# A change to a kernel

A Trainium2 kernel in Tile. Each change is traced through the code before it is run; then its result is given, and at the end why.

## The inputs

From the reference program:

~~~python
D_MODEL = 1024
BATCH = 1
SEQ = 512
DEPTH = 1
DEC_BATCH = 8
DEC_SEQ = 4
PAST_LEN = 2048
PAGE_SIZE = 128
D_ATT = D_MODEL // 2
D_SSM = D_MODEL - D_ATT
HEAD_DIM = 64
N_HEADS = D_ATT // HEAD_DIM
SSM_GROUP = 16
N_SSM_GROUPS = D_SSM // SSM_GROUP
SSM_STATE = 64
BRANCHES = ((128, 1), (512, 4), (2048, 16))
W_MAX = max(w for w, _ in BRANCHES)
N_BUCKETS = 32
MAX_DISTANCE = W_MAX
D_FF = ((8 * D_MODEL // 3 + 127) // 128) * 128
D_PLE = 256
D_IN = 3 * D_ATT + D_SSM
BLOCK_Q = 128
EPS = 1e-6
NEG = -1e30
kernel_name = 'hybrid_dilated_attn_s5_decoder_step'
_drawn_inputs = setup_inputs
def setup_inputs(seed: int = 0) -> dict:
    key = jax.random.key(seed)
    ks = iter(jax.random.split(key, 40))
    f32 = jnp.float32
    def nrm(shape, scale):
        return scale * jax.random.normal(next(ks), shape, f32)
    def gain(shape):
        return 1.0 + 0.05 * jax.random.normal(next(ks), shape, f32)
    cache_len = min(W_MAX, PAST_LEN)
    G, N, I = N_SSM_GROUPS, SSM_STATE, SSM_GROUP
    return {
        'x_prompt': nrm((BATCH, SEQ, D_MODEL), 1.0),
        'x_sample': nrm((DEC_BATCH, DEC_SEQ, D_MODEL), 1.0),
        'p_prompt': nrm((DEPTH, BATCH, SEQ, D_PLE), 1.0),
        'p_sample': nrm((DEPTH, DEC_BATCH, DEC_SEQ, D_PLE), 1.0),
        'cache_k': nrm((DEPTH, DEC_BATCH, cache_len, N_HEADS, HEAD_DIM), 1.0),
        'cache_v': nrm((DEPTH, DEC_BATCH, cache_len, N_HEADS, HEAD_DIM), 1.0),
        'state_ssm_re': nrm((DEPTH, DEC_BATCH, G, N), 0.1),
        'state_ssm_im': nrm((DEPTH, DEC_BATCH, G, N), 0.1),
        'rel_bias': nrm((N_BUCKETS, N_HEADS), 0.5),
        'w_in': nrm((DEPTH, D_MODEL, D_IN), D_MODEL ** -0.5),
        'w_out': nrm((DEPTH, D_MODEL, D_MODEL), D_MODEL ** -0.5),
        'norm_mix': gain((DEPTH, D_MODEL)),
        'norm_att_out': gain((DEPTH, D_ATT)),
        'norm_ssm_out': gain((DEPTH, D_SSM)),
        'norm_ffn': gain((DEPTH, 2, D_MODEL)),
        'ffn_w_gate': nrm((DEPTH, 2, D_MODEL, D_FF), D_MODEL ** -0.5),
        'ffn_w_up': nrm((DEPTH, 2, D_MODEL, D_FF), D_MODEL ** -0.5),
        'ffn_w_down': nrm((DEPTH, 2, D_FF, D_MODEL), D_FF ** -0.5),
        'ssm_a_re': -0.5 * jnp.exp(nrm((DEPTH, G, N), 0.02)),
        'ssm_a_im': jnp.pi * jnp.arange(N, dtype=f32)[None, None, :] + nrm((DEPTH, G, N), 0.02),
        'ssm_log_dt': jax.random.uniform(next(ks), (DEPTH, G), f32, math.log(1e-3), math.log(1e-1)),
        'ssm_b_re': nrm((DEPTH, G, N, I), (2 * I) ** -0.5),
        'ssm_b_im': nrm((DEPTH, G, N, I), (2 * I) ** -0.5),
        'ssm_c_re': nrm((DEPTH, G, I, N), (2 * N) ** -0.5),
        'ssm_c_im': nrm((DEPTH, G, I, N), (2 * N) ** -0.5),
        'ssm_d': nrm((DEPTH, D_SSM), 1.0),
        'w_glu': nrm((DEPTH, D_SSM, D_SSM), D_SSM ** -0.5),
        'b_glu': nrm((DEPTH, D_SSM), 0.01),
        'norm_ple': gain((DEPTH, D_MODEL)),
        'w_ple_gate': nrm((DEPTH, D_MODEL, D_MODEL), D_MODEL ** -0.5),
        'w_ple_proj': nrm((DEPTH, D_PLE, D_MODEL), D_PLE ** -0.5),
        'norm_final': gain((D_MODEL,)),
    }
def setup_inputs(seed=0):
    import zlib
    import numpy as np
    out = dict(_drawn_inputs(seed))
    spreads = {}
    factors = {'ssm_a_re': 17.137, 'b_glu': 24.797, 'norm_ple': 8.0}
    for name, (base, spread) in spreads.items():
        noise = np.random.default_rng([zlib.crc32(name.encode()), seed]).standard_normal(out[name].shape)
        drawn = base * np.exp(spread * noise) if base else spread * noise
        out[name] = __import__('jax').numpy.asarray(drawn.astype(out[name].dtype))
    for name, factor in factors.items():
        out[name] = (out[name] * factor).astype(out[name].dtype)
    return out
~~~

## The kernel

This version passes the check below. Parts that the changes do not touch are left out, as marked.

~~~python
import math
from contextlib import ExitStack
import numpy as np
import concourse.bass as bass
import concourse.tile as tile
from concourse import mybir
from concourse.masks import make_identity
from concourse._compat import with_exitstack
F32 = mybir.dt.float32
F32R = mybir.dt.float32r
I32 = mybir.dt.int32
AF = mybir.ActivationFunctionType
ALU = mybir.AluOpType
AX = mybir.AxisListType
P = 128
D = 1024
KB = D // P
S = 512
DB, DS = 8, 4
NS = DB * DS
NT = S + NS
HT = NT // 2
FF = 2816
FB = FF // P
DA = 512
HB = DA // P
NH, HD = 8, 64
G, N, I = 32, 64, 16
T = 8
NC = S // T
CC = NC + 2 * DB
CY = NC + DB
PAST = 2048
EPS = 1e-6
NEG = -1e30
BRANCHES = ((128, 1), (512, 4), (2048, 16))
NBUCK = 32
OHF, OHN, OHB, OHW, OHP = 0, 128, 256, 768, 896
OHC = OHP + 640
WB = 4
RB = 3
FG = (((0, 11), (11, 11)),) * 2
WK = 6
KO = [4, 5, 6, 7, 0, 1, 2, 3]
TS = True
ENG = {mybir.EngineType.SP}
MAINS = [(t[0], int(t[1])) for t in ("q0 q1 q2 q3 u0 u1 k0 u2 k1 u3 k2 v0 k3 v1 v2 v3 g0 g1 g2 g3 o0 o1 o2 o3 o4 o5 o6 o7 ").split()]
ORDER = ("SQ B M F B M F E E M E M E QR M SQ E SQ SQ M B B SQ E SQ SA SQ M B SQ SA B SA SQ SA M E SQ M E E SQ "
         "M E B SQ M K K SQ B SA SQ E M E SQ M SA SA E aq SQ M SQ SA SQ M SB E SQ SA SQ E SQ M V SQ K SQ SB SB "
         "SA SA SQ SB SB SB aq aq SB SB SQ SQ E K SB SB SB M E at M ap E M V E SQ M at V aq K SQ SQ K E O0 ap "
         "aq at SQ M O0 at G SQ ap ap G aq V E at aq aq ap O0 O0 at M E M aq ap M at E O0 at SQ aq O0 ap ap O0 "
         "B E aq O0 M E at O0 aq ap SQ O0 M SQ at B O0 ap O0 O1 X O1 O0 O0 at E O0 O1 O1 M aq O1 O1 at O1 X ap "
         "aq M E ap O1 O1 aq at aq O1 aq O1 at at O1 ap at X O1 ap ap O1 ap O1 X X E ")
MIX = {mybir.EngineType.PE, mybir.EngineType.Pool, mybir.EngineType.DVE, mybir.EngineType.Activation}
def _bucket(dist):
    exact = NBUCK // 2
    ratio = np.log(np.maximum(dist, 1) / exact) / np.log(2048 / exact)
    large = np.minimum(exact + (ratio * (NBUCK - exact)).astype(np.int64), NBUCK - 1)
    return np.where(dist < exact, dist, large)
# ... lines 60 to 90 left out
def decoder_step(ctx: ExitStack, tc: tile.TileContext, a: dict, o: list):
    nc = tc.nc
    V, A, PE, SP, Q = nc.vector, nc.scalar, nc.tensor, nc.sync, nc.gpsimd
    def dram(t, off, dims):
        return bass.AP(tensor=t.tensor, offset=t.offset + off, ap=dims)
    base = ctx.enter_context(tc.tile_pool(name="base", bufs=1))
    wpool = ctx.enter_context(tc.tile_pool(name="wpool", bufs=1))
    small = ctx.enter_context(tc.tile_pool(name="small", bufs=2))
    dpool = ctx.enter_context(tc.tile_pool(name="dpool", bufs=1, space=bass.MemoryType.DRAM))
    def sb(pool, shape, name, dt=F32, **kw):
        return pool.tile(shape, dt, name=name, **kw)
    qD = dpool.tile([NS, DA], F32, name="qD")
    btD = dpool.tile([NH, P, 641], F32, name="btD")
    rvD = dpool.tile([NH, 640], F32, name="rvD")
    pD = dpool.tile([8, P, 512], F32, name="pD")
    coD = dpool.tile([8, P, 576], F32, name="coD")
    mD = dpool.tile([P, G, P], F32, name="mD")
    tabD = dpool.tile([4, P, 512], F32, name="tabD")
# ... lines 109 to 135 left out
    def wplan(src, ks, rot=False):
        wlist.append((src, list(ks), rot))
    def wemit():
# ... lines 139 to 141 left out
        raw = wpool.tile([P, 8, P], F32, name="raw", bufs=RB)
# ... lines 143 to 147 left out
        for p in parts:
            hi = wpool.tile([P, 4, P], F32R, name="whi", bufs=WB)
            lo = wpool.tile([P, 4, P], F32R, name="wlo", bufs=WB)
# ... lines 151 to 154 left out
    def wnext():
        while wpos[0] < len(wlist) and len(wready) <= 2:
            wemit()
        return wready.pop(0)
    def mm_tile(ps, operand, ks):
        ks = list(ks)
        done = 0
        while done < len(ks):
            hi, lo, part = wnext()
            for j, k in enumerate(part):
                assert k == ks[done], (part, ks, done)
                zh, zl = operand(k)
                for n, (wt, z) in enumerate(((hi, zh), (hi, zl), (lo, zh))):
                    for h in range(2):
                        PE.matmul(ps[:, h, :HT], wt[:, j, :], z[:, h * HT:(h + 1) * HT],
                                  start=done == 0 and n == 0, stop=done == len(ks) - 1 and n == 2)
                done += 1
    def mm_pair(p0, p1, operand):
        hs_ = [wready.pop(0) for _ in range(4)]
        for hf in range(2):
            for ps, (hi, lo, part) in ((p0, hs_[hf]), (p1, hs_[2 + hf])):
                for j, k in enumerate(part):
                    zh, zl = operand(k)
                    for n, (wt, z) in enumerate(((hi, zh), (hi, zl), (lo, zh))):
                        for h in range(2):
                            PE.matmul(ps[:, h, :HT], wt[:, j, :], z[:, h * HT:(h + 1) * HT],
                                      start=hf == 0 and j == 0 and n == 0, stop=hf == 1 and j == 3 and n == 2)
    def wsrc(w, ncol, k0, nk, c0):
        return dram(w, k0 * P * ncol + c0, [[ncol, P], [P * ncol, nk], [1, P]])
    def xk(k):
        return xh[k // HB][:, k % HB, :], xl[k // HB][:, k % HB, :]
    def v2(ap):
        return ap.rearrange("p (h n) -> p h n", h=2)
    copies = []
    def cache_copies():
        n = 2044 * DA
        q = n // 4
        for b in range(DB):
            for src, dst in ((a["cache_k"], o[6]), (a["cache_v"], o[7])):
                for j in range(4):
                    e = q // 16
                    copies.append((dram(dst, b * PAST * DA + j * q, [[e, 16], [1, e]]),
                                   dram(src, (b * PAST + DS) * DA + j * q, [[e, 16], [1, e]])))
    cache_copies()
    def some_copy():
        if copies:
            d, s_ = copies.pop(0)
            SP.dma_start(d, s_)
    class Stat:
        def __init__(self, n, adders=(V,)):
            self.n = n
            self.adders = adders
            self.v = None
            self.accs = []
            self.k = 0
        def add(self, src):
            i = self.k % len(self.adders)
            self.k += 1
            if i == len(self.accs):
                self.accs.append(sb(small, [P, NT], "sacc", bufs=2))
                A.activation(self.accs[i], src, AF.Square)
            else:
                sq = tmp()
                A.activation(sq, src, AF.Square)
                self.adders[i].tensor_tensor(self.accs[i], self.accs[i], sq, ALU.add)
# ... lines 220 to 243 left out
        def __call__(self):
            if self.v is None:
                for _ in self.steps():
                    pass
            return self.v
    def rsqrt_small(m, t, y):
        V.tensor_scalar(y.bitcast(I32), m.bitcast(I32), -0.5, 1597463007.0, ALU.mult, ALU.add)
        for _ in range(3):
            V.scalar_tensor_tensor(t, y, -0.5, y, ALU.mult, ALU.mult)
            V.tensor_tensor(t, t, m, ALU.mult)
            V.scalar_tensor_tensor(y, t, 1.5, y, ALU.add, ALU.mult)
    def flat(t):
        return t.rearrange("p a b -> p (a b)")
    def split_gain(src, g, hi, lo):
        A.activation(hi, src, AF.Copy, scale=g)
        V.scalar_tensor_tensor(lo, src, g, hi.bitcast(F32), ALU.mult, ALU.subtract)
    def split(src, hi, lo):
        A.copy(hi, src)
        V.tensor_tensor(lo, src, hi.bitcast(F32), ALU.subtract)
    cur = {}
    def tmp():
        return cur["s2"].tile([P, NT], F32, name="s2", tag="s2")
    def s2(shape, name, dt=F32):
        return cur["s2"].tile(shape, dt, name=name, tag="s2")
    def psm(shape=None, name="sm"):
        return cur["sm"].tile(shape or [P, 512], F32, name=name, tag="sm")
    def psm2():
        return cur["acc"].tile([P, 2, 512], F32, name="acc", tag="acc")
    acc = psm2
    def phase(st, n_acc, n_sm, n_s2):
        cur["acc"] = st.enter_context(tc.tile_pool(name="psA", bufs=n_acc, space=bass.MemoryType.PSUM))
        cur["sm"] = st.enter_context(tc.tile_pool(name="psS", bufs=n_sm, space=bass.MemoryType.PSUM))
        cur["s2"] = st.enter_context(tc.tile_pool(name="tmps", bufs=n_s2))
    def ffn_plan(idx):
        wg, wu, wd = (a[n][0, idx] for n in ("ffn_w_gate", "ffn_w_up", "ffn_w_down"))
        for f0, nf in FG[idx]:
            for f in range(nf):
                for w in (wg, wu):
                    wplan(wsrc(w, FF, 0, KB, (f0 + f) * P), range(KB), True)
            for m in KO:
                for k0, nk in dparts(nf):
                    wplan(wsrc(wd, D, f0 + k0, nk, m * P), range(k0, k0 + nk))
    def dparts(nf):
        return [(k, min(8, nf - k)) for k in range(0, nf, 8)]
    def ffn(idx, hpool, rstd, after_x, work):
        for gi, (f0, nf) in enumerate(FG[idx]):
            hh = sb(hpool, [P, nf, NT], "hh", F32R, bufs=1)
            hl = sb(hpool, [P, nf, NT], "hl", F32R, bufs=1)
            for f in range(nf):
                pg = acc()
                if idx == 0 and gi == 0 and f == 0:
                    pu = acc()
                    mm_pair(pg, pu, xk)
# ... lines 297 to 320 left out
    def next_norm(gidx, st):
        def f(m):
            st.add(x[:, m, :])
            zh, zl = xk(m)
            split_gain(x[:, m, :], gains[:, gidx, m:m + 1], zh, zl)
        return f
# ... lines 327 to 337 left out
    PLE = [("p", 0), ("p", 1)] + [z for m in range(KB) for z in (("w", m), ("p", m + 2))][:-4] + [("w", KB - 2), ("w", KB - 1)]
# ... lines 339 to 343 left out
    def setup(pool, s4):
# ... lines 345 to 375 left out
        for h in range(NH):
            Q.dma_start(btD[h, :, 0:640], dram(rvD, h * 640, [[0, P], [1, 640]]))
            yield
        t3 = sb(pool, [16, 3, P], "t3")
# ... lines 380 to 389 left out
        def col(n=1):
            i = n_[0]
            n_[0] += n
            assert n_[0] <= 28
            return q[:, i, :] if n == 1 else q[:, i:i + n, :]
# ... lines 395 to 399 left out
        MAG = 12582912.0
# ... lines 401 to 431 left out
        A.activation(sh, zi, AF.Sin, scale=0.5)
        A.activation(ch, e1, AF.Sin, scale=-0.5, bias=halfpi)
# ... lines 434 to 447 left out
        def cmul(xr, xi, ar, ai, br, bi, t1, t2, neg_im=False):
            V.tensor_tensor(t1, ar, br, ALU.mult)
            V.tensor_tensor(t2, ai, bi, ALU.mult)
            V.tensor_tensor(xr, t1, t2, ALU.subtract)
            V.tensor_tensor(t1, ar, bi, ALU.mult)
            V.tensor_tensor(t2, ai, br, ALU.mult)
            if neg_im:
                V.scalar_tensor_tensor(xi, t1, -1.0, t2, ALU.mult, ALU.subtract)
            else:
                V.tensor_tensor(xi, t1, t2, ALU.add)
# ... lines 458 to 563 left out
        for hf in range(2):
# ... lines 565 to 606 left out
    with ExitStack() as st:
        phase(st, 3, 2, 10)
        hpool = st.enter_context(tc.tile_pool(name="hpool", bufs=1))
        spool = st.enter_context(tc.tile_pool(name="spool", bufs=1))
# ... lines 611 to 617 left out
        for hf in (1, 0):
# ... lines 619 to 635 left out
        for hf in (1, 0):
# ... lines 637 to 656 left out
        def work():
            next(gen, None)
# ... lines 659 to 664 left out
    with ExitStack() as st:
        st.enter_context(tc.manual_schedule(engines=MIX))
        phase(st, 2, 4, 5)
        big = st.enter_context(tc.tile_pool(name="big", bufs=1))
        wkp = st.enter_context(tc.tile_pool(name="wkp", bufs=WK))
        kkp = st.enter_context(tc.tile_pool(name="kkp", bufs=4))
        qbp = st.enter_context(tc.tile_pool(name="qbp", bufs=2))
        sp5 = st.enter_context(tc.tile_pool(name="sp5", bufs=8))
        wk = lambda shape, name: wkp.tile(shape, F32, name=name, tag="wk")
        s5 = lambda shape, name: sp5.tile(shape, F32, name=name, tag="s5")
        kk2 = lambda name: kkp.tile([P, 2, DA], F32, name=name, tag="kk")
# ... lines 676 to 683 left out
        def proj():
            ps = acc()
            mm_tile(ps, xk, KO)
            return ps
        rstd = st1
        def q_tile(m):
            ps = proj()
            def evac():
                V.scalar_tensor_tensor(v2(qT[:, m, :]), ps[:, :, :HT], 0.125, v2(rstd.v), ALU.mult, ALU.mult)
            return evac
        def q_rows():
            pq = psm([NS, 512])
            for m in range(4):
                PE.transpose(pq[:, m * P:(m + 1) * P], qT[:, m, S:], ident)
            qs = s2([NS, 512], "qs")
            A.copy(qs, pq)
            Q.dma_start(qD, qs)
            for e in range(2):
                pr = slice(64 * e, 64 * e + 64)
                A.copy(qbd[pr, :, :, 4 * e:4 * e + 4], qT[pr, :, S:].rearrange("p m (b t) -> p m b t", b=DB))
            yield
# ... lines 705 to 713 left out
            def evac():
                for h in range(2):
                    n0, n1 = h * HT, min((h + 1) * HT, S)
                    V.tensor_tensor(ub[:, :, n0 // T:n1 // T].rearrange("p s c -> p c s"),
                                    ps[:, h, :n1 - n0].rearrange("p (c s) -> p c s", s=T),
                                    rstd.v[:, n0:n1].rearrange("p (c s) -> p c s", s=T), ALU.mult)
                for s0, c0 in ((0, NC), (4, CY)):
                    V.tensor_tensor(ub[:, s0:s0 + 4, c0:c0 + DB].rearrange("p s c -> p c s"),
                                    ps[:, 1, S - HT:HT].rearrange("p (c s) -> p c s", s=DS),
                                    rstd.v[:, S:].rearrange("p (c s) -> p c s", s=DS), ALU.mult)
            return evac
        def s5_half(hf):
            pcs = {}
            def load_pc(qd):
                pcs[qd] = wk([P, 2, 4, 2, N], "pc")
                SP.dma_start(pcs[qd].rearrange("p i a b c -> p i (a b c)"),
                             dram(pD, 2 * (2 * hf + qd) * P * 512, [[512, P], [P * 512, 2], [1, 512]]))
            Us = {}
            def chunks_first(bl):
                U = Us[bl] = wk([CC, 8, T, I], "U")
                for sh in range(2):
                    ps = psm([CC, 4, P])
                    for kk in range(4):
                        PE.transpose(ps[:, kk, :], us[hf][:, bl, 7 - (4 * sh + kk), :], ident)
                    A.copy(U[:, :, 4 * sh:4 * sh + 4, :], ps.rearrange("c k (g i) -> c g k i", i=I))
            def rows_first(bl):
                for gh in range(2):
                    ps = psm([P, 4, CC])
                    for g in range(4):
                        PE.transpose(ps[:, g, :], Us[bl][:, 4 * gh + g].rearrange("c k i -> c (k i)"), ident[:CC, :CC])
                    A.copy(UC[:, 8 * bl + 4 * gh:8 * bl + 4 * gh + 4, :], ps)
# ... lines 745 to 748 left out
            UC = wk([P, 16, CC], "UC")
            rows_first(0)
            load_pc(0)
            chunks_first(1)
            yield
            rows_first(1)
            yield
            H = wk([P, 2, 8, CY + 2], "H")
            gs = [H[:, i, :, 1:NC + 1] for i in range(2)]
            for qd in range(2):
                c4 = 2 * hf + qd
                pss = []
                for i in range(2):
                    ps = psm([P, 4, CC])
                    pss.append(ps)
                    for r in range(4):
                        for gp in range(2):
                            PE.matmul(ps[64 * gp:64 * gp + 64, r, :], pcs[qd][:, i, r, gp, :],
                                      UC[:, 8 * qd + 2 * r + gp, :], start=True, stop=True)
                if qd == 0:
                    load_pc(1)
                r_ = slice(4 * qd, 4 * qd + 4)
                t1, t2 = s2([P, 4, NC], "rt"), s2([P, 4, NC], "rt")
                cr, ci = tab[:, 0, r_, :], tab[:, 1, r_, :]
                V.tensor_tensor(t1, pss[0][:, :, :NC], cr, ALU.mult)
                V.tensor_tensor(t2, pss[1][:, :, :NC], ci, ALU.mult)
                V.tensor_tensor(gs[0][:, r_, :], t1, t2, ALU.add)
                V.tensor_tensor(t1, pss[1][:, :, :NC], cr, ALU.mult)
                V.tensor_tensor(t2, pss[0][:, :, :NC], ci, ALU.mult)
                V.tensor_tensor(gs[1][:, r_, :], t1, t2, ALU.subtract)
                for i in range(2):
                    V.tensor_tensor(hs[:, i, :, 4 * c4:4 * c4 + 4], pss[i][:, :, CY:].rearrange("p r b -> p b r"),
                                    hA[:, i, :, 4 * c4:4 * c4 + 4], ALU.add)
                yield
            R_ = slice(8 * hf, 8 * hf + 8)
            for r in range(8):
                for i in range(2):
                    V.tensor_tensor_scan(gs[i][:, r, :], r8[:, 8 * hf + r:8 * hf + r + 1].to_broadcast([P, NC]),
                                         gs[i][:, r, :], 0.0, ALU.mult, ALU.add)
            yield
            t1, t2, t3 = (s2([P, 8, NC], "rt") for _ in range(3))
            V.tensor_tensor(t1, gs[0], tab[:, 0], ALU.mult)
            V.tensor_tensor(t2, gs[1], tab[:, 1], ALU.mult)
            V.tensor_tensor(t3, gs[0], tab[:, 1], ALU.mult)
            V.tensor_tensor(gs[0], t1, t2, ALU.subtract)
            V.tensor_tensor(t1, gs[1], tab[:, 0], ALU.mult)
            V.tensor_tensor(gs[1], t1, t3, ALU.add)
            V.tensor_copy(hfin[:, :, R_], H[:, :, :, NC])
            V.memset(H[:, :, :, 0], 0.0)
            for i in range(2):
                V.tensor_copy(H[:, i, :, NC:CY], h0[:, i, :, R_].rearrange("p b r -> p r b"))
            oms = {}
            def load_om(bl):
                prb = 2 * hf + bl
                om = wk([P, 2, 4, T * I], "om")
                for i in range(2):
                    SP.dma_start(om[:, i], coD[2 * prb + i].rearrange("p (r l) -> p r l", r=4)[:, :, I:])
                mm = wk([P, 8, P], "mm")
                SP.dma_start(f2(mm), dram(mD, prb * 8 * P, [[G * P, P], [1, 8 * P]]))
                oms[bl] = om, mm
            load_om(0)
            yield
            yss = []
            for bl in range(2):
                om, mm = oms[bl]
                ys = wk([CY, T, 8, I], "ys")
                yss.append(ys)
                pss = [psm([CY, 4, P]) for _ in range(2)]
                for r in range(4):
                    for gp in range(2):
                        PE.matmul(pss[gp][:, r, :], UC[:, 8 * bl + 2 * r + gp, 0:CY], mm[:, 2 * r + gp, :],
                                  start=True, stop=False)
                    for i in range(2):
                        for gp in range(2):
                            pr = slice(64 * gp, 64 * gp + 64)
                            PE.matmul(pss[gp][:, r, :], H[pr, i, 4 * bl + r, 0:CY], om[pr, i, r, :],
                                      start=False, stop=i == 1)
                for gp in range(2):
                    A.activation(ys.rearrange("c t (r g) o -> c g r t o", g=2)[:, gp],
                                 pss[gp].rearrange("c r (t o) -> c r t o", o=I), AF.Gelu_apprx_tanh)
                if bl == 0:
                    load_om(1)
                yield
            for bl in range(2):
                zh, zl = xh[0][:, 2 * hf + bl], xl[0][:, 2 * hf + bl]
                for th in range(2):
                    ps = psm([P, 4, CY])
                    for t in range(4):
                        PE.transpose(ps[:, t, :], yss[bl][:, 4 * th + t].rearrange("c g o -> c (g o)"), ident[:CY, :CY])
                    for c0, c1, n_, sl in ((0, S, T, slice(4 * th, 4 * th + 4)), (S, NT, DS, slice(0, 4)))[:2 - th]:
                        ch = lambda z: z[:, c0:c1].rearrange("p (c t) -> p t c", t=n_)[:, sl, :]
                        split(ps[:, :, (0 if c0 == 0 else NC):(NC if c0 == 0 else CY)], ch(zh), ch(zl))
                yield
        def k_tile(m):
            ps = proj()
            def evac():
                V.tensor_tensor(v2(kT[:, m, :]), ps[:, :, :HT], v2(rstd.v), ALU.mult)
            return evac
        def rows(src, dst):
            ps = psm([P, 4, P])
            for i in range(4):
                PE.transpose(ps[:, i, :], src[:, i * P:(i + 1) * P], ident)
            A.copy(dst, ps)
        def k_rows():
            for m in range(4):
                t_ = s2([P, 4, P], "ko")
                rows(kT[:, m, :], t_)
                SP.dma_start(dram(o[2], m * P, [[DA, P], [P * DA, 4], [1, P]]), t_)
                yield
            ps = psm([NS, 512])
            for j in range(4):
                PE.transpose(ps[:, j * P:(j + 1) * P], kT[:, j, S:], ident)
            t_ = s2([NS, 512], "ks")
            A.copy(t_, ps)
            SP.dma_start(dram(o[6], 2044 * DA, [[PAST * DA, DB], [DA, DS], [1, DA]]), t_)
            yield
            for gr in range(2):
                pw = [psm([NS, 4, 16], "pw") for _ in range(2)]
                for h in range(NH):
                    pr = slice(64 * (h % 2), 64 * (h % 2) + 64)
                    PE.matmul(pw[h % 2][:, h // 2, :], kT[pr, h // 2, S:], qT[pr, h // 2, S + 16 * gr:S + 16 * gr + 16],
                              start=True, stop=True)
                for e in range(2):
                    V.tensor_tensor(scs[gr][:NS, 3].rearrange("p b (t h) -> p (b t) h", h=NH)[:, :, e::2],
                                    pw[e].rearrange("p h t -> p t h"),
                                    bnew[:, 4 * gr:4 * gr + 4].rearrange("p b t h -> p (b t) h")[:, :, e::2], ALU.add)
            yield
        vT = {}
        def v_tile(m):
            ps = proj()
            def evac():
                vT[m] = tmp()
                V.tensor_tensor(v2(vT[m]), ps[:, :, :HT], v2(rstd.v), ALU.mult)
            return evac
        def v_rows():
            for m in range(4):
                t_ = vT.pop(m)
                rows(t_, vt[:, :, m * P:(m + 1) * P])
                ps = psm([NS, P])
                PE.transpose(ps, t_[:, S:], ident)
                A.copy(vs[:, m * P:(m + 1) * P], ps)
                if m == 3:
                    SP.dma_start(dram(o[3], 0, [[DA, P], [P * DA, 4], [1, DA]]), vt)
                    SP.dma_start(dram(o[7], 2044 * DA, [[PAST * DA, DB], [DA, DS], [1, DA]]), vs)
                yield
        att = qT
        units = [(hp, i) for hp in range(4) for i in range(4)]
        bts, Ls, pts = {}, {}, {}
        def load_bt(hp):
            for e in range(2):
                bts[hp, e] = s5([P, 512], "bt")
                Q.dma_start(bts[hp, e], dram(btD, (2 * hp + e) * P * 641 + 127, [[640, P], [1, 512]]))
        def att_q():
            load_bt(0)
            yield
            for u, (hp, i) in enumerate(units):
                w = (i + 1) * P
                pss, mns = [], []
                for e in range(2):
                    pr = slice(64 * e, 64 * e + 64)
                    ps = psm()
                    PE.matmul(ps[:, :w], qT[pr, hp, i * P:(i + 1) * P], kT[pr, hp, 0:w], start=True, stop=True)
                    pss.append(ps)
                for e in range(2):
                    Ls[u, e] = L = s5([P, 512], "L")
                    mn = sb(small, [P, 4], "mn", bufs=4)
                    mns.append(mn)
                    V.tensor_tensor_reduce(L[:, :w], pss[e][:, :w], bts[hp, e][:, 512 - w:], -1.0, 3e38, ALU.add,
                                           ALU.min, mn[:, 0:1])
                    A.activation(L[:, :w], L[:, :w], AF.Exp, scale=-1.0, bias=mn[:, 0:1], accum_out=mn[:, 1:2])
                for e in range(2):
                    V.reciprocal(mns[e][:, 2:3], mns[e][:, 1:2])
                    A.activation(Ls[u, e][:, :w], Ls[u, e][:, :w], AF.Copy, scale=mns[e][:, 2:3])
                if i == 3 and hp < 3:
                    load_bt(hp + 1)
                yield
        def att_t():
            for u, (hp, i) in enumerate(units):
                w = (i + 1) * P
                if i < 2:
                    ps = psm([P, 2, 256])
                    for e in range(2):
                        L = Ls.pop((u, e))
                        for j in range(i + 1):
                            PE.transpose(ps[:, e, j * P:(j + 1) * P], L[:, j * P:(j + 1) * P], ident)
                    pt = s5([P, 2, 256], "pt")
                    A.copy(pt[:, :, :w], ps[:, :, :w])
                    pts[u] = [pt[:, e, :] for e in range(2)]
                else:
                    pts[u] = []
                    for e in range(2):
                        L = Ls.pop((u, e))
                        ps = psm()
                        for j in range(i + 1):
                            PE.transpose(ps[:, j * P:(j + 1) * P], L[:, j * P:(j + 1) * P], ident)
                        pt = s5([P, 512], "pt")
                        A.copy(pt[:, :w], ps[:, :w])
                        pts[u].append(pt)
                yield
        def att_p():
            for u, (hp, i) in enumerate(units):
                pt = pts.pop(u)
                po = psm([P, P], "po")
                for j in range(i + 1):
                    for e in range(2):
                        h = 2 * hp + e
                        PE.matmul(po[64 * e:64 * e + 64, :], vt[:, j, h * HD:(h + 1) * HD],
                                  pt[e][:, j * P:(j + 1) * P], start=j == 0, stop=j == i)
                A.copy(att[:, hp, i * P:(i + 1) * P], po)
                yield
        ck, cv = a["cache_k"], a["cache_v"]
        KD = 3
        def k_load(b, jp, f):
            t_ = kk2("kk")
            r0, step = ((2 * jp, 16), (1536 + 2 * jp, 4))[f]
            Q.dma_start(f2(t_), dram(ck, (b * PAST + r0) * DA, [[step * DA, P], [1, 2 * DA]]))
            return t_
        def sample_scores():
            todo = [(b, jp, f) for b in range(DB) for jp in range(2) for f in range(2)]
            ld, qbs = {}, {}
            def load(n):
                if n < len(todo):
                    ld[n] = k_load(*todo[n])
            def load_q(n):
                if 2 * n < len(todo):
                    b, jp, _ = todo[2 * n]
                    qbs[n] = qbp.tile([P, 2, DA], F32, name="qb", tag="qb")
                    Q.dma_start(f2(qbs[n]), dram(qD, (b * DS + 2 * jp) * DA, [[0, P], [1, 2 * DA]]))
            for n in range(KD):
                load(n)
            yield
            load_q(0)
            yield
            for n, (b, jp, f) in enumerate(todo):
                if f == 0:
                    load_q(n // 2 + 1)
                load(n + KD)
                t_ = ld.pop(n)
                V.tensor_tensor(t_, t_, qbs[n // 2], ALU.mult)
                V.tensor_reduce(scs[b // 4][:, f, b % 4, 16 * jp:16 * jp + 16], t_.rearrange("p f (h d) -> p (f h) d", d=HD),
                                AX.X, ALU.add)
                yield
        def sample_b1():
            kb = {}
            def load(b):
                if b < DB:
                    kb[b] = s5([P, 512], "kb1")
                    Q.dma_start(kb[b], dram(ck, (b * PAST + 1920) * DA, [[DA, P], [1, DA]]))
            load(0)
            yield
            prev = None
            for b in range(DB + 1):
                if prev is not None:
                    bp, kt1 = prev
                    pb1 = psm([P, NH, DS], "pb1")
                    for m in range(4):
                        PE.matmul(pb1[:, 2 * m:2 * m + 2, :], kt1[:, m, :], qbd[:, m, bp, :], start=True, stop=True)
                    V.tensor_tensor(scs[bp // 4][:, 2, bp % 4].rearrange("p (t h) -> p t h", h=NH),
                                    pb1.rearrange("p h t -> p t h"), bb1, ALU.add)
                if b < DB:
                    ps = psm()
                    kb1 = kb.pop(b)
                    for m in range(4):
                        PE.transpose(ps[:, m * P:(m + 1) * P], kb1[:, m * P:(m + 1) * P], ident)
                    load(b + 1)
                    kt1 = s5([P, 4, P], "kt1")
                    A.copy(kt1, ps.rearrange("p (m k) -> p m k", m=4))
                    prev = b, kt1
                yield
        def sample_out(gr):
            sc = scs[gr]
            s3 = lambda i, n=P: sc[:n, i].rearrange("p b (t h) -> p (b t) h", h=NH)
            bq = lambda t: t[:, None, :].to_broadcast([P, 16, NH])
            fs = lambda i, n=P: sc[:n, i].rearrange("p b x -> p (b x)")
            V.tensor_tensor(s3(0), s3(0), bq(bfar), ALU.add)
            V.tensor_tensor(s3(1), s3(1), bq(bnear), ALU.add)
            mx = s2([P, P], "mx")
            V.tensor_tensor(mx, fs(1), fs(2), ALU.max)
            V.tensor_tensor(mx, mx, fs(0), ALU.max)
            V.tensor_tensor(mx[:NS], mx[:NS], fs(3, NS), ALU.max)
            yield
            ps = psm()
            PE.transpose(ps[:, :P], mx, ident)
            m1 = sb(small, [P, 4], "m1", bufs=2)
            V.tensor_reduce(m1[:, 0:1], ps[:, :P], AX.X, ALU.max)
            dg = sb(small, [P, P], "diag", bufs=2)
            V.tensor_scalar(dg, ident, m1[:, 0:1], None, ALU.mult)
            yield
            pm = psm()
            PE.matmul(pm[:, :P], ones, dg, start=True, stop=True)
            for i, n_ in ((0, P), (1, P), (2, P), (3, NS)):
                V.tensor_tensor(fs(i, n_), fs(i, n_), pm[:n_, :P], ALU.subtract)
            pz = wk([P, 2, 4, 160], "pz")
            pz = [pz[:, i] for i in range(2)]
            dv = lambda t: t.rearrange("p b (t x) -> p b t x", x=40)[:, :, :, 0:8]
            s4v = lambda i, n=P: sc[:n, i].rearrange("p b (t h) -> p b t h", h=NH)
            for i in range(2):
                V.memset(pz[i], 0.0)
                A.activation(dv(pz[i]), s4v(i), AF.Exp)
            A.activation(fs(2), fs(2), AF.Exp)
            A.activation(fs(3, NS), fs(3, NS), AF.Exp)
            yield
            su = s2([P, 4, 4, 8], "su")
            V.tensor_tensor(su, s4v(2), dv(pz[1]), ALU.add)
            V.tensor_tensor(su, su, dv(pz[0]), ALU.add)
            V.tensor_tensor(su[:NS], su[:NS], s4v(3, NS), ALU.add)
            order = [None] + [(j, f) for j in range(DS) for f in range(2)]
            vld = {}
            def load(n):
                if n < len(order):
                    r0, step = (1920, 1) if n == 0 else ((order[n][0], 16), (1536 + order[n][0], 4))[order[n][1]]
                    vld[n] = [wk([P, 2, DA], "vv") for _ in range(2)]
                    for e in range(2):
                        Q.dma_start(vld[n][e], dram(cv, ((4 * gr + 2 * e) * PAST + r0) * DA,
                                                    [[step * DA, P], [PAST * DA, 2], [1, DA]]))
            load(0)
            yield
            ps = psm()
            PE.matmul(ps[:, 0:1], su.rearrange("p b t h -> p (b t h)"), ones[:, 0:1], start=True, stop=True)
            V.reciprocal(m1[:, 1:2], ps[:, 0:1])
            po = psm([P, 512], "po")
            for n, jf in enumerate(order):
                load(n + 1)
                v_ = vld.pop(n)
                for b in range(4):
                    lt = sc[:, 2, b] if n == 0 else pz[jf[1]][:, b, 32 * jf[0]:32 * jf[0] + 32]
                    PE.matmul(po[32 * b:32 * b + 32, :], lt, v_[b // 2][:, b % 2, :], start=n == 0, stop=n == len(order) - 1)
                if n == 0:
                    for b in range(4):
                        PE.matmul(po[32 * b:32 * b + 32, :], sc[:NS, 3, b], vs, start=False, stop=False)
                yield
            rv = s2([P, NH, HD], "rvv")
            V.scalar_tensor_tensor(rv, po.rearrange("p (h d) -> p h d", d=HD), m1[:, 1:2],
                                   sel_h[:, :, None].to_broadcast([P, NH, HD]), ALU.mult, ALU.mult)
            yield
            pf = psm([P, 4, 16], "pf")
            for m in range(4):
                PE.matmul(pf[:, m, :], rv[:, 2 * m:2 * m + 2, :].rearrange("p h d -> p (h d)"), sel_t, start=True, stop=True)
            V.tensor_copy(att[:, :, S + 16 * gr:S + 16 * gr + 16], pf)
            yield
        ssm_st, att_st = Stat(DA, (Q,)), Stat(DA)
        att_st.accs.append(sb(small, [P, NT], "sacc", bufs=2))
        att_sq = att_st.accs[0][:, :S]
        rs = {1: ssm_st, 0: att_st}
        def glu(m):
            ps = acc()
            mm_tile(ps, lambda k: (xh[0][:, k, :], xl[0][:, k, :]), range(4))
            def evac():
                sg = tmp()
                A.activation(v2(sg), ps[:, :, :HT], AF.Sigmoid, bias=bglu[:, m:m + 1])
                z = tmp()
                V.tensor_tensor(z, xh[0][:, m, :].bitcast(F32), xl[0][:, m, :].bitcast(F32), ALU.add)
                V.tensor_tensor(sg, sg, z, ALU.mult)
                ssm_st.add(sg)
                split_gain(sg, gains[:, 4, 4 + m:5 + m], xh[1][:, m, :], xl[1][:, m, :])
            return evac
        def out_tile(half, m, oh, ol):
            ps = acc()
            mm_tile(ps, lambda k: (oh[:, k, :], ol[:, k, :]), range(4))
            def evac():
                t_ = tmp()
                V.tensor_tensor(v2(t_), ps[:, :, :HT], v2(rs[half].v), ALU.mult)
                V.tensor_tensor(x[:, m, :], x[:, m, :], t_, ALU.add)
            return evac
        def att_split():
            for m in range(4):
                sq = att_sq if m == 0 else tmp()[:, :S]
                A.activation(sq, att[:, m, :S], AF.Square)
                if m:
                    V.tensor_tensor(att_sq, att_sq, sq, ALU.add)
                split_gain(att[:, m, :S], gains[:, 4, m:m + 1], xh[0][:, m, :S], xl[0][:, m, :S])
                yield
            sq = s2([P, 4, NS], "sqs")
            A.activation(sq, att[:, :, S:], AF.Square)
            V.tensor_reduce(att_st.accs[0][:, S:], sq.rearrange("p m t -> p t m"), AX.X, ALU.add)
            t_ = s2([P, 4, NS], "ats")
            V.tensor_tensor(t_, att[:, :, S:], gains[:, 4, 0:4][:, :, None].to_broadcast([P, 4, NS]), ALU.mult)
            split(t_, xh[0][:, :, S:], xl[0][:, :, S:])
            yield
        evs = []
        make = {"q": q_tile, "u": u_tile, "k": k_tile, "v": v_tile, "g": glu,
                "o": lambda m: out_tile(1, m, xh[1], xl[1])}
        def mains():
            for c, m in MAINS:
                evs.append(make[c](m))
                yield
        def evacs():
            n = 0
            while True:
                evs[n]()
                n += 1
                yield
        gens = {"M": mains(), "E": evacs(), "F": rstd.steps(), "G": rs[1].steps(), "QR": q_rows(), "SQ": sample_scores(),
                "B": sample_b1(), "SA": s5_half(0), "SB": s5_half(1), "K": k_rows(), "V": v_rows(),
                "aq": att_q(), "at": att_t(), "ap": att_p(), "O0": sample_out(0), "O1": sample_out(1), "X": att_split()}
        total = {"M": len(MAINS), "E": len(MAINS), "F": 2, "G": 2, "QR": 1, "SQ": 34, "B": DB + 2, "SA": 11, "SB": 11,
                 "K": 6, "V": 4, "aq": 17, "at": 16, "ap": 16, "O0": 15, "O1": 15, "X": 5}
        count = dict.fromkeys(gens, 0)
        pos = {c: max(i for i, z in enumerate(MAINS) if z[0] == c) + 1 for c in "qukvgo"}
        at_ = {z: i + 1 for i, z in enumerate(MAINS)}
        n_in = max(pos[c] for c in "qukv")
        def need(t, n):
            if t == "M":
                r = [("E", n - 1)]
                if MAINS[n][0] == "g":
                    r += [("SA", 11), ("SB", 11)]
                if MAINS[n][0] == "o":
                    r += [("E", pos["g"])]
                return r
            if t == "E":
                return [("M", n + 1), ("G" if MAINS[n][0] == "o" else "F", 2)]
            if t == "F":
                return [("M", 1)]
            if t == "G":
                return [("E", pos["g"])]
            if t == "QR":
                return [("E", pos["q"])]
            if t == "SQ":
                return [("QR", 1)] if n else []
            if t == "B":
                return [("QR", 1)] if n > 1 else []
            if t in ("SA", "SB"):
                hf = t == "SB"
                return [("E", at_["u", 2 * hf + 1])] + ([("SA", 9)] if hf and n == 1 else []) + ([("M", n_in)] if n > 8 else [])
            if t == "K":
                return [("E", at_["k", n])] if n < 4 else [("E", max(pos["k"], pos["q"]))]
            if t == "V":
                return [("E", at_["v", n])]
            if t == "aq":
                hp = (n - 1) // 4
                return [("E", max(at_["q", hp], at_["k", hp]))] if n else []
            if t == "at":
                return [("aq", n + 2)]
            if t == "ap":
                return [("at", n + 1), ("V", n // 4 + 1)]
            if t == "O0":
                return [("SQ", 18), ("B", 6), ("K", 6)] + ([("V", 4)] if n > 3 else [])
            if t == "O1":
                return [("SQ", 34), ("B", 10), ("K", 6)] + ([("O0", 15), ("V", 4)] if n > 1 else [])
            if t == "X":
                return [("E", pos["g"])] + ([("ap", 4 * n + 4)] if n < 4 else [("O0", 15), ("O1", 15)])
        def do(t):
            if count[t] >= total[t]:
                return
            for z, c in need(t, count[t]):
                while count[z] < c:
                    do(z)
            count[t] += 1
            next(gens[t])
        for t in ORDER.split():
            do(t)
        for t in total:
            while count[t] < total[t]:
                do(t)
        ps = psm()
        PE.transpose(ps[:32, :P], hfin.rearrange("p i r -> p (i r)"), ident)
        for i in range(2):
            PE.transpose(ps[:, P * (i + 1):P * (i + 2)], hs[:, i].rearrange("p b r -> p (b r)"), ident)
        so = s2([P, 3 * P], "so")
        A.copy(so[:32, :P], ps[:32, :P])
        A.copy(so[:, P:], ps[:, P:3 * P])
        for i in range(2):
            SP.dma_start(dram(o[4 + i], 0, [[P, 16], [1, P]]), so[16 * i:16 * i + 16, :P])
            SP.dma_start(dram(o[8 + i], 0, [[P, P], [1, P]]), so[:, P * (i + 1):P * (i + 2)])
    with ExitStack() as st:
        phase(st, 3, 2, 8)
        st3 = Stat(D)
        alt = st.enter_context(tc.tile_pool(name="alt", bufs=1))
        gfin = sb(alt, [P, D], "gfin")
        pT = [sb(alt, [P, 2, NT], f"pT{i}", F32R) for i in range(2)]
        ah, al = xh[0], xl[0]
        xh[0] = sb(alt, [P, HB, NT], "xh2", F32R)
        xl[0] = sb(alt, [P, HB, NT], "xl2", F32R)
        with ExitStack() as st_h:
            hpool = st_h.enter_context(tc.tile_pool(name="hpool2", bufs=1))
            f = next_norm(1, st2)
            evs = []
            for n, m in enumerate(KO):
                evs.append(out_tile(0, m, ah, al))
                if n == 0:
                    for _ in rs[0].steps():
                        pass
                evs[n]()
                f(m)
            prep = p_rows()
            ffn(1, hpool, st2, next_norm(3, st3), lambda: next(prep, None))
        while copies:
            some_copy()
        for _ in prep:
            pass
        fin = st.enter_context(tc.tile_pool(name="fin", bufs=1))
        xo = sb(fin, [P, 5, D], "xo")
        ssq = sb(fin, [P, 5, KB], "ssq")
        V.memset(ssq, 0.0)
        ppt = {}
        def ple_proj(m):
            pp = acc()
            mm_tile(pp, lambda k: (pT[0][:, k, :], pT[1][:, k, :]), range(2))
            ppt[m] = s2([P, NT], "pp")
            A.copy(v2(ppt[m]), pp[:, :, :HT])
        def ple_out(m, ps, c0, n):
            c = slice(c0, c0 + n)
            g1 = s2([P, n], "g1")
            V.tensor_tensor(g1, ps, st3()[:, c], ALU.mult)
            A.activation(g1, g1, AF.Sigmoid)
            V.tensor_tensor(g1, ppt[m][:, c], g1, ALU.mult)
            V.tensor_tensor(x[:, m, c], x[:, m, c], g1, ALU.add)
        def rows_out(m, i0, i1):
            gb = gfin[:, m * P:(m + 1) * P]
            n = min(i1, 4) - i0
            ps = psm([P, 4, P])
            for i in range(i0, min(i1, 4)):
                PE.transpose(ps[:, i - i0, :], x[:, m, i * P:(i + 1) * P], ident)
            sq = s2([P, P], "sq")
            for i in range(i0, min(i1, 4)):
                A.activation(sq, ps[:, i - i0, :], AF.Square, accum_out=ssq[:, i, m:m + 1])
            V.tensor_tensor(xo[:, i0:i0 + n, m * P:(m + 1) * P], ps[:, :n], gb[:, None, :].to_broadcast([P, n, P]), ALU.mult)
            if i1 == 5:
                ps5 = psm()
                PE.transpose(ps5[:NS, :P], x[:, m, S:], ident)
                A.activation(sq[:NS], ps5[:NS, :P], AF.Square, accum_out=ssq[:NS, 4, m:m + 1])
                V.tensor_tensor(xo[:NS, 4, m * P:(m + 1) * P], ps5[:NS, :P], gb[:NS], ALU.mult)
        def finish(i0, i1):
            ms = sb(small, [P, 3, 5], "ms")
            n = i1 - i0
            V.tensor_reduce(ms[:, 1, :n], ssq[:, i0:i1], AX.X, ALU.add)
            V.tensor_scalar(ms[:, 0, :n], ms[:, 1, :n], 1.0 / D, EPS, ALU.mult, ALU.add)
            rsqrt_small(ms[:, 0, :n], ms[:, 1, :n], ms[:, 2, :n])
            for i in range(i0, i1):
                w = P if i < 4 else NS
                r_ = ms[:w, 2, i - i0:i - i0 + 1]
                A.activation(xo[:w, i, :512], xo[:w, i, :512], AF.Copy, scale=r_)
                V.tensor_scalar(xo[:w, i, 512:], xo[:w, i, 512:], r_, None, ALU.mult)
                dst = o[0] if i < 4 else o[1]
                SP.dma_start(dram(dst, i * P * D if i < 4 else 0, [[D, w], [1, D]]), xo[:w, i, :])
        ple_proj(0)
        ple_proj(1)
        for m in range(KB - 2):
            pg = acc()
            mm_tile(pg, xk, KO)
            for h in range(2):
                ple_out(m, pg[:, h, :HT], h * HT, HT)
            rows_out(m, 0, 5)
            ple_proj(m + 2)
        hs_ = [wnext() for _ in range(4)]
        pgs = [acc() for _ in range(2)]
        for h, (c0, n, i0, i1) in enumerate(((0, 256, 0, 2), (256, 288, 2, 5))):
            for m in (KB - 2, KB - 1):
                ps = pgs[m - KB + 2][:, h, :n]
                for q, (hi, lo, part) in enumerate(hs_[2 * (m - KB + 2):2 * (m - KB + 2) + 2]):
                    for j, k in enumerate(part):
                        zh, zl = xk(k)
                        for e, (wt, z) in enumerate(((hi, zh), (hi, zl), (lo, zh))):
                            PE.matmul(ps, wt[:, j, :], z[:, c0:c0 + n], start=q == 0 and j == 0 and e == 0,
                                      stop=q == 1 and j == len(part) - 1 and e == 2)
                ple_out(m, ps, c0, n)
                rows_out(m, i0, i1)
            finish(i0, i1)
_INS = ['x_prompt', 'x_sample', 'p_prompt', 'p_sample', 'cache_k', 'cache_v', 'state_ssm_re', 'state_ssm_im',
        'rel_bias', 'w_in', 'w_out', 'norm_mix', 'norm_att_out', 'norm_ssm_out', 'norm_ffn', 'ffn_w_gate',
        'ffn_w_up', 'ffn_w_down', 'ssm_a_re', 'ssm_a_im', 'ssm_log_dt', 'ssm_b_re', 'ssm_b_im', 'ssm_c_re',
        'ssm_c_im', 'ssm_d', 'w_glu', 'b_glu', 'norm_ple', 'w_ple_gate', 'w_ple_proj', 'norm_final']
_OUTS = [(1, 512, 1024), (8, 4, 1024), (1, 1, 512, 8, 64), (1, 1, 512, 8, 64), (1, 1, 32, 64), (1, 1, 32, 64),
         (1, 8, 2048, 8, 64), (1, 8, 2048, 8, 64), (1, 8, 32, 64), (1, 8, 32, 64)]
def run_tile(nc, args, outs):
    with tile.TileContext(nc, schedule_with_timeline_sim=TS) as tc:
        with tc.manual_schedule(engines=ENG):
            decoder_step(tc, args, outs)
def kernel(**inputs):
    from concourse.bass_utils import run_bass_kernel_spmd as _run
    import concourse.bacc as _bacc
    nc = _bacc.Bacc("TRN2", target_bir_lowering=False, num_devices=1)
    arrays, args = {}, {}
    given = {name: np.ascontiguousarray(inputs[name]) for name in _INS}
    given["const_oh"], given["const_bm"] = _shape_constants()
    for name, v in given.items():
        arrays[f"in_{name}_dram"] = v
        args[name] = nc.dram_tensor(f"in_{name}_dram", v.shape, mybir.dt.from_np(v.dtype), kind="ExternalInput").ap()
    outs = [nc.dram_tensor(f"out_{i}_dram", s, F32, kind="ExternalOutput").ap() for i, s in enumerate(_OUTS)]
# ... lines 1328 to 1331 left out
~~~

## The check

Each version is built for the chip and then run in the instruction-level simulator with its race detector on. The run must end, and the outputs must be finite and agree with the reference within bounds. A version can fail by a data race, a semaphore race, a deadlock, NaN or inf, wrong values, a read of memory that it has not written, or a refusal by the build. The simulator fills memory that was never written with NaN and refuses most reads of bytes that still belong to an earlier tile. Tile gives a tile its slot at its first write; tiles of one tag take their slots in the order in which the code first writes them, while other ready work may be reordered; a deadlock over slots is found when the kernel is built.

## Change 1, to the kernel above

~~~diff
--- before.py
+++ after.py
@@ -1169,7 +1169,7 @@
                 return [("QR", 1)] if n > 1 else []
             if t in ("SA", "SB"):
                 hf = t == "SB"
-                return [("E", at_["u", 2 * hf + 1])] + ([("SA", 9)] if hf and n == 1 else []) + ([("M", n_in)] if n > 8 else [])
+                return [("E", at_["u", 2 * hf + 1])] + ([("SA", 9)] if hf and n <= 1 else []) + ([("M", n_in)] if n > 8 else [])
             if t == "K":
                 return [("E", at_["k", n])] if n < 4 else [("E", max(pos["k"], pos["q"]))]
             if t == "V":
~~~

### Trace

1. The single hunk is in `need`: for SB, `("SA", 9)` changes from `n == 1` to `n <= 1`. It directly touches no buffer, bank, shape or index. It can move when steps are emitted by `do`, and so the order in which tiles of tags `wk`, `s2`, `sm` and `acc` are first written.

2. Could the new need recurse without end? SA steps 0 to 8 require only `("E", at_["u", 1])`, which is E 6, and the `n > 8` term is not reached. Nothing there asks for SB, so recursion ends.

3. Counts at the first `SB` in ORDER. MAINS numbers: q0-q3 are 1-4, u0 5, u1 6, k0 7, u2 8, k1 9, u3 10, k2 11, v0 12, k3 13, v1 14, v2 15, v3 16, g0 17. Walking ORDER gives, before that `SB`: M 15, E 13, SA 8, K 2, aq 1, SQ 18, V 0. Before the change SB step 0 ran with SA at 8. Now SA step 8 is forced first, giving SA 9, then SB 1.

4. The following tokens are `E SQ SA SQ E SQ M V`.
 - `E` gives E 14, so v1 is evacuated.
 - `SA` was step 8; now it is step 9, and `n > 8` needs M `n_in`, which is 16. M step 15 (v3) needs E 14, present, so M becomes 16 here. SA becomes 10.
 - `E` gives E 15, so v2 is evacuated.
 - `M` was v3; now it is step 16, g0. `MAINS[n][0] == "g"` adds `("SA", 11), ("SB", 11)`.
 So SA step 10 and all of SB steps 1 to 10 are emitted at this token, before the first `V`.

5. Does early SA 10 or SB overwrite `xh[0]` that input projections still read? SA and SB steps 9 and 10 write it, and M is already 16, so q, u, k and v matmuls all precede. That closes. For `acc` with two slots, v3 and g0 are outstanding while E is 15; that also fits.

6. Do the `s2` slots suffice? `phase(st, 2, 4, 5)` gives tag `s2` five slots. `v_tile` evacuation does `vT[m] = tmp()`, and such a tile lives until `t_ = vT.pop(m)` in `v_rows`, whose transposes and row copies are its readers. At the forced SB steps E is 15 and V is 0, so v0, v1 and v2 are written and none has been read by `v_rows`. Three slots are held.

7. Which SB step uses most? The printed yields of `s5_half`, against a total of 11, leave one in the omitted lines at the start: steps 3 and 4 are the two `qd` trips, 5 the scan, 6 the rotation. Steps 3 and 4 need two `rt` tiles each: 3 + 2 = 5, which fits. Step 6 has `t1, t2, t3 = (s2([P, 8, NC], "rt") for _ in range(3))`. Vector writes t1, then t2, then t3, and only then reads t1 and t2 in `V.tensor_tensor(gs[0], t1, t2, ALU.subtract)`. At the write of t3 the live tiles are v0, v1, v2, t1 and t2: five. t3 needs a sixth.

8. Can any v tile be freed meanwhile? The block runs under `manual_schedule(engines=MIX)`, with PE, Pool, DVE and Activation in MIX, so these engines keep the written order. Freeing v0 needs `rows(t_, ...)`, PE transposes of `V` step 0, written after this token. Ahead of them on PE stand the matmuls of SB step 7, `H[pr, i, 4 * bl + r, 0:CY]`, which read `H` produced after t3. So t3 waits for v0's readers, these stand behind PE matmuls waiting for H, and H waits for t3. The cycle closes.

9. Check against the unchanged order: V step 0 precedes SB step 6, and E 16 and V step 1 come after it, so v1 and v2 plus three `rt` tiles make exactly five. SA step 6 runs with E 12 and holds v0 only, so four. The counting agrees with a pass there.

10. Remaining places: later M tokens run one ahead, with `need` still pulling E and G as required. The `wk` use at SB step 0 lies partly in omitted lines and is not judged; it is not needed.

11. Weighing: races are not suggested, as Tile supplies waits. The slot cycle over tag `s2` holds on every schedule, because the orders involved are fixed, and it is met when the kernel is built. The forecast is a deadlock over slots.

Verdict before the run: it deadlocks (chance of passing: 4 in 100).

### Result

The version deadlocked.

~~~text
DeadlockException: Deadlock detected!
Tile qb_6922 (needed by I-6923, InstDMACopy from kernel.py::976) is waiting for a slot of tag 'qb' (without tag= or offset=, a tile's tag is its name) of pool 'qbp' (bufs=2); all of that tag's slots are held by qb_6531, qb_6620.
Tile rt_6759 (needed by I-6762, InstTensorTensor from kernel.py::792) is waiting for a slot of tag 's2' of pool 'tmps' (bufs=5); all of that tag's slots are held by rt_6757, rt_6758, s2_6213, s2_6529, s2_6618.
If the tiles on a line above must be live at the same time, raise bufs= for their tag or give some of them another tag.
  line 1328, in kernel: run_tile(nc, args, outs)
  line 1314, in run_tile: with tile.TileContext(nc, schedule_with_timeline_sim=TS) as tc:
~~~

## Trying a fix

Steps 4 and 6 to 8 found it: `rt_6759` is t3, held out by `rt_6757`, `rt_6758` and three `s2` tiles, v0 to v2; `qb_6922` likely waits behind stalled Vector. ORDER must supply SA's ninth step before SB without advancing SA and g0.

~~~diff
--- before.py
+++ after.py
@@ -47,5 +47,5 @@
 MAINS = [(t[0], int(t[1])) for t in ("q0 q1 q2 q3 u0 u1 k0 u2 k1 u3 k2 v0 k3 v1 v2 v3 g0 g1 g2 g3 o0 o1 o2 o3 o4 o5 o6 o7 ").split()]
 ORDER = ("SQ B M F B M F E E M E M E QR M SQ E SQ SQ M B B SQ E SQ SA SQ M B SQ SA B SA SQ SA M E SQ M E E SQ "
-         "M E B SQ M K K SQ B SA SQ E M E SQ M SA SA E aq SQ M SQ SA SQ M SB E SQ SA SQ E SQ M V SQ K SQ SB SB "
+         "M E B SQ M K K SQ B SA SQ E M E SQ M SA SA E aq SQ M SQ SA SQ M SA SB E SQ SQ E SQ M V SQ K SQ SB SB "
          "SA SA SQ SB SB SB aq aq SB SB SQ SQ E K SB SB SB M E at M ap E M V E SQ M at V aq K SQ SQ K E O0 ap "
          "aq at SQ M O0 at G SQ ap ap G aq V E at aq aq ap O0 O0 at M E M aq ap M at E O0 at SQ aq O0 ap ap O0 "
~~~

Moving one SA token before the first SB meets the kept need explicitly. After `SB E SQ SQ`, SA is 9 and SB is 1, as in the passing order, so M again emits v3 and V frees v0 before the rotation. The new risk is `wk`: `ys` now precedes SB's first tile, but its matmuls have read `om`, `mm` and `H`. Left-out lines add slight doubt; no pool grows. Chance of passing: 94 in 100.

The patched version passed the check.

The run confirms that this order clears both waits and hides no second fault; the patched version was not run on a chip. The patch cures the fault and keeps `n <= 1`. SA's ninth step no longer comes after SB's first one and E's fourteenth, but the change already forces that; the patch only keeps the later `SA` token from emitting SA's tenth step early. That `tab` is SB's first `wk` tile rests on left-out lines. A sixth `s2` slot is another place, but its space was not tested.

## Why change 1 failed

The deciding rule is that when all of a tag's slots are held, the next tile of that tag waits until an earlier one frees a slot. It is in the message and in the statement of the check; the order that makes the wait endless is in the code.

Before the change, the `SA` token after the first `SB` was still SA's ninth step. It pulled no v3 forward, so the following `M` emitted v3 rather than g0, and the first `V` came ahead of SB's rotation.

On a chip. The build stops while the instructions are being ordered, so no program exists and nothing reaches a chip.

The trace in hindsight. Steps 4, 7 and 8 decided it and hold: g0's need emits SB before V, t3 is the sixth live `s2` tile, and PE's written order closes the cycle. Step 6 also names the row copies as readers of a v tile, but `A.copy(dst, ps)` reads the `ps` tile and only the transposes read the v tile. Step 8 rested on `manual_schedule` keeping written order on the engines in MIX; both results are consistent with that. Step 7 inferred one yield in left-out lines; the total of 11 and the rt tiles in the message support it. The `qb` wait was not listed in the trace, but it is likely downstream, and it is gone in the patched version. Step 10 left `wk` at SB step 0 open; the patched version keeps SA 9 ahead of that step and passed.

To carry over. When a prerequisite in a demand-driven emission order is tightened, replay the order to the next tokens and count the live tiles of each shared tag at the moved steps, including those whose readers are now emitted later. A token whose step was already pulled forward emits the step after it, so it may have to move as well.
